# Gap-filling DRAM copies on the gpsimd queue split into small pieces and paced by the progress of the sync queue

A Trainium2 kernel in Tile, reviewed for correctness before it was run.

## The reference

~~~python
import numpy as np
def setup_inputs():
    batch, length, dim = (32, 4096, 256)
    window_size = 64
    stride = 32
    return {'x': np.random.randn(batch, length, dim).astype(np.float32), 'window_size': window_size, 'stride': stride}
def reference(x: np.ndarray, window_size: int, stride: int) -> np.ndarray:
    batch, length, dim = x.shape
    n_windows = (length - window_size) // stride + 1
    result = np.zeros((batch, n_windows, window_size, dim), dtype=np.float32)
    for i in range(n_windows):
        start = i * stride
        result[:, i] = x[:, start:start + window_size].copy()
    return result
import numpy as _np_drawn
_drawn = setup_inputs
def setup_inputs():
    _np_drawn.random.seed(210685406)
    return _drawn()
~~~

## The kernel before

This version passed the check below.

~~~python
from contextlib import ExitStack
import concourse.bass as bass
import concourse.tile as tile
from concourse import mybir
from concourse._compat import with_exitstack
DIRECT, IN, OUT = 32768, 16384, 16384
class Copier:
    def __init__(self, x, out, B, L, D, W, S, n_win):
        assert W == 2 * S and L % S == 0
        self.x, self.out = x, out
        self.B = B
        self.blk = S * D
        self.nb = L // S
        self.nw = n_win
    def xap(self, block, dims):
        return bass.AP(self.x.tensor, self.x.offset + block * self.blk, dims)
    def oap(self, half_window, dims):
        return bass.AP(self.out.tensor, self.out.offset + half_window * self.blk, dims)
    def windows(self, q, b, w0, n, half=None, piece=DIRECT):
        blk = self.blk
        row = [1, 2 * blk if half is None else blk]
        h = half or 0
        return q.dma_start(
            out=self.oap((b * self.nw + w0) * 2 + h, [[2 * blk, n], row]),
            in_=self.xap(b * self.nb + w0 + h, [[blk, n], row]),
            max_dma_last_dim=piece,
        )
    def load(self, q, t, b, c, rows):
        p, step, n, unit = rows
        return q.dma_start(
            out=t[p : p + (n - 1) * step + 1 : step, :],
            in_=self.xap(b * self.nb + c + p // unit, [[step // unit * self.blk, n], [1, self.blk]]),
            max_dma_last_dim=IN,
        )
    def store(self, q, t, b, c, rows, half):
        p, step, n, unit = rows
        w = b * self.nw + c + p // unit - half
        return q.dma_start(
            out=self.oap(2 * w + half, [[2 * step // unit * self.blk, n], [1, self.blk]]),
            in_=t[p : p + (n - 1) * step + 1 : step, :],
            max_dma_last_dim=OUT,
        )
class Staging:
    def __init__(self, c, tc, pool, dtype, items, bufs):
        self.c, self.items = c, items
        self.tiles = [pool.tile([128, c.blk], dtype, name=f"xb{i}") for i in range(bufs)]
        self.loaded = [tc.alloc_semaphore(f"loaded{i}") for i in range(bufs)]
        self.stored = [tc.alloc_semaphore(f"stored{i}") for i in range(bufs)]
        self.spilt = tc.alloc_semaphore("spilt")
        self.ended = tc.alloc_semaphore("ended")
        self.count = {sem: 0 for sem in (*self.loaded, *self.stored, self.spilt, self.ended)}
        self.after_load, self.after_store = {}, {}
    def issue(self, dma, sem):
        dma.then_inc(sem, 16)
        self.count[sem] += 16
    def load(self, q, g):
        i = g % len(self.tiles)
        b = self.items[g]
        if self.count[self.stored[i]]:
            q.wait_ge(self.stored[i], self.count[self.stored[i]])
        parts = [(k, 4, 32, 1) for k in range(4)] if g == 0 else [(0, 1, 128, 1)]
        for rows in parts:
            self.issue(self.c.load(q, self.tiles[i], b, 0, rows), self.loaded[i])
        self.after_load[g] = self.count[self.loaded[i]]
    def put(self, q, g, part, half, sem):
        k, n = part
        i = g % len(self.tiles)
        self.issue(self.c.store(q, self.tiles[i], self.items[g], 0, (k, n, 128 // n, 1), half), sem)
    def store(self, q, g):
        i = g % len(self.tiles)
        q.wait_ge(self.loaded[i], self.after_load[g])
        for half in (0, 1):
            n = 2 if (2 * g + half) % 4 < 2 else 1
            for k in range(n):
                self.put(q, g, (k, n), half, self.stored[i])
        self.after_store[g] = self.count[self.stored[i]]
    def store_pair(self, q, g):
        for k in (g, g + 1):
            q.wait_ge(self.loaded[k % len(self.tiles)], self.after_load[k])
        even, odd = (0, 2), (1, 2)
        for k, part, half in ((g, even, 1), (g, odd, 0), (g + 1, odd, 0), (g + 1, even, 1)):
            self.put(q, k, part, half, self.spilt)
        self.put(q, g, even, 0, self.ended)
        q.wait_ge(self.spilt, self.count[self.spilt])
        for k, part, half in ((g + 1, even, 0), (g, odd, 1), (g + 1, odd, 1)):
            self.put(q, k, part, half, self.ended)
    def wait_stored(self, q, g):
        if g in self.after_store:
            q.wait_ge(self.stored[g % len(self.tiles)], self.after_store[g])
        else:
            q.wait_ge(self.spilt, self.count[self.spilt])
    def run(self, q):
        bufs = len(self.tiles)
        for first in range(0, len(self.items), bufs):
            group = range(first, min(first + bufs, len(self.items)))
            for g in group:
                self.load(q, g)
            pair = group[-1] == len(self.items) - 1
            for g in group[:-2] if pair else group:
                self.store(q, g)
            if pair:
                self.store_pair(q, group[-2])
@with_exitstack
def kernel_body(
    ctx: ExitStack,
    tc: tile.TileContext,
    x: bass.AP,
    window_size: bass.AP,
    stride: bass.AP,
    out: bass.AP,
):
    nc = tc.nc
    W, S = int(window_size), int(stride)
    B, L, D = x.shape
    n_win = (L - W) // S + 1
    assert out.shape == (B, n_win, W, D)
    c = Copier(x, out, B, L, D, W, S, n_win)
    staged = [1, 4, 7, 10, 13, 16, 19, 22, 24, 26, B - 3, B - 2]
    place = {b: g for g, b in enumerate(staged)}
    direct = [b for b in range(B) if b not in staged]
    pool = ctx.enter_context(tc.tile_pool(name="xb", bufs=1))
    st = Staging(c, tc, pool, x.dtype, staged, 6)
    ring_d, ring_s, ring_r = nc.sync, nc.scalar, nc.gpsimd
    done = tc.alloc_semaphore("done")
    rest = tc.alloc_semaphore("rest")
    back = tc.alloc_semaphore("back")
    total = {done: 0, rest: 0, back: 0}
    def count(dma, sem):
        dma.then_inc(sem, 16)
        total[sem] += 16
    def blocks(part):
        for b, w, half in part:
            count(c.windows(ring_d, b, w, 16, half), done)
    def remainder(i, b, w, n, half=None, piece=DIRECT):
        count(c.windows(ring_r, b, w, n, half, piece), back if i == len(direct) - 4 and n == 15 else rest)
    first, last = 48, B - 1
    halves = [(b, w + (15 if w >= first else 0), half) for b in direct for w in range(0, 112, 16) for half in (0, 1)]
    spoilt = {(b + d, 0 if d > 0 else c.nw - 16, 0 if d > 0 else 1): g for b, g in place.items() for d in (1, -1) if b + d in direct}
    halves = [h for h in halves if h not in spoilt]
    spoilt = sorted(spoilt, key=spoilt.get)
    with tc.tile_critical():
        st.run(ring_s)
        for i, b in enumerate(direct[:-1]):
            if i in (12, 15):
                remainder(i, last, first, 2, int(i > 12), DIRECT // 2)
            if i == len(direct) - 2:
                remainder(i, last, first + 2, 13)
            remainder(i, b, first, 15, piece=DIRECT // 2 if i in (0, 1, 2, 6) else DIRECT)
        ring_r.drain()
        blocks(halves[:1])
        ring_d.wait_ge(back, 16)
        blocks(halves[1:])
        for h in spoilt:
            b = h[0] + (-1 if h[1] == 0 else 1)
            st.wait_stored(ring_d, place[b])
            blocks([h])
        total[st.ended] = st.count[st.ended]
        for sem, n in total.items():
            ring_d.wait_ge(sem, n)
_INS = ['x', 'window_size', 'stride']
_OUTS = [((32, 127, 64, 256), 'float32')]
_NUMBERS = {'window_size': 64, 'stride': 32}
def kernel(**inputs):
    import numpy as _np
    import concourse.bacc as _bacc
    import concourse.tile as _tile
    from concourse import mybir as _mybir
    from concourse.bass_utils import run_bass_kernel_spmd as _run
    nc = _bacc.Bacc("TRN2", target_bir_lowering=False, num_devices=1)
    arrays, args = {}, []
    for name in _INS:
        if name in _NUMBERS:
            args.append(_NUMBERS[name])
            continue
        a = _np.ascontiguousarray(inputs[name])
        if a.dtype.kind in "iu":
            a = a.astype(_np.int64)
        arrays[f"in_{name}_dram"] = a
        args.append(nc.dram_tensor(f"in_{name}_dram", a.shape, _mybir.dt.from_np(a.dtype), kind="ExternalInput").ap())
    for i, (shape, dtype) in enumerate(_OUTS):
        dt = _mybir.dt.from_np(_np.dtype(dtype))
        args.append(nc.dram_tensor(f"out_{i}_dram", shape, dt, kind="ExternalOutput").ap())
    with _tile.TileContext(nc) as tc:
        kernel_body(tc, *args)
    r = _run(nc, [arrays], core_ids=[0])
    got = tuple(r.results[0][f"out_{i}_dram"] for i in range(len(_OUTS)))
    return got[0]
~~~

## The change

The change cuts the fifteen-window middle copies of each direct batch but the last into five-window pieces, and for batch 31 cuts the 13-window copy into 5, 5 and 3 windows and the two two-window half copies into four single-block copies, to balance the load over the DMA engines. The pieces are released gradually: before each one but the first, gpsimd waits until the sync queue's block copies have advanced by a matching share. The former hold on the sync queue, the `back` semaphore, goes away. Every fourth block copy on sync uses smaller descriptors.

~~~diff
--- before.py
+++ after.py
@@ -122,35 +122,40 @@
     st = Staging(c, tc, pool, x.dtype, staged, 6)
     ring_d, ring_s, ring_r = nc.sync, nc.scalar, nc.gpsimd
     done = tc.alloc_semaphore("done")
     rest = tc.alloc_semaphore("rest")
-    back = tc.alloc_semaphore("back")
-    total = {done: 0, rest: 0, back: 0}
+    total = {done: 0, rest: 0}
     def count(dma, sem):
         dma.then_inc(sem, 16)
         total[sem] += 16
-    def blocks(part):
+    def blocks(part, piece=DIRECT):
         for b, w, half in part:
-            count(c.windows(ring_d, b, w, 16, half), done)
-    def remainder(i, b, w, n, half=None, piece=DIRECT):
-        count(c.windows(ring_r, b, w, n, half, piece), back if i == len(direct) - 4 and n == 15 else rest)
+            count(c.windows(ring_d, b, w, 16, half, piece), done)
     first, last = 48, B - 1
     halves = [(b, w + (15 if w >= first else 0), half) for b in direct for w in range(0, 112, 16) for half in (0, 1)]
     spoilt = {(b + d, 0 if d > 0 else c.nw - 16, 0 if d > 0 else 1): g for b, g in place.items() for d in (1, -1) if b + d in direct}
     halves = [h for h in halves if h not in spoilt]
     spoilt = sorted(spoilt, key=spoilt.get)
+    rows = [(b, first + r, 5, None) for b in direct[:-1] for r in (0, 5, 10)]
+    rows += [(last, first + r, n, None) for r, n in ((2, 5), (7, 5), (12, 3))]
+    odd = [(last, first + r, 1, half) for r in (0, 1) for half in (0, 1)]
+    drip, engine = [], 0
+    for i, part in enumerate(rows):
+        if engine == 4 and i >= len(rows) * (5 - len(odd)) // 6 and odd:
+            drip.append(odd.pop(0))
+            engine += 1
+        drip.append(part)
+        engine = (engine + part[2]) % 16
+    assert not odd
     with tc.tile_critical():
         st.run(ring_s)
-        for i, b in enumerate(direct[:-1]):
-            if i in (12, 15):
-                remainder(i, last, first, 2, int(i > 12), DIRECT // 2)
-            if i == len(direct) - 2:
-                remainder(i, last, first + 2, 13)
-            remainder(i, b, first, 15, piece=DIRECT // 2 if i in (0, 1, 2, 6) else DIRECT)
+        for i, (b, w, n, half) in enumerate(drip):
+            if i:
+                ring_r.wait_ge(done, 16 * (len(halves) * i // len(drip)))
+            count(c.windows(ring_r, b, w, n, half), rest)
         ring_r.drain()
-        blocks(halves[:1])
-        ring_d.wait_ge(back, 16)
-        blocks(halves[1:])
+        for i, h in enumerate(halves):
+            blocks([h], DIRECT if i % 4 != 2 else DIRECT // 2)
         for h in spoilt:
             b = h[0] + (-1 if h[1] == 0 else 1)
             st.wait_stored(ring_d, place[b])
             blocks([h])
~~~

## The check

The check is the build for the chip, then a run in the instruction-level simulator with its race detector on. The run must end, and the outputs must be finite and agree with the reference within bounds. The ways it can end:

A. it passes
B. a data race: two accesses to the same memory (SBUF, PSUM or DRAM) that nothing orders, a PSUM bank conflict among them
C. a semaphore race: a wait that different increments can meet, or an increment or clear that is not ordered with a wait and can change what the wait sees
D. deadlock or hang: instructions wait on each other for ever, whether the build finds the cycle, the simulator stops, or the run times out
E. NaN or inf turns up in an output or on the way
F. wrong values: finite, but they differ from the reference by more than the check allows
G. a read of memory that was never written or still holds another tile's data, or an access out of bounds
H. the build refuses the kernel: no space, an operand or instruction that the hardware rules do not allow, or a check of the builder such as low-precision accumulation
I. the chip stops the program with an error

## The review, before the run

**Coverage of the output.** There are 20 direct batches and `last` is 31.
- `halves` covers windows 0–47 and 63–126, so windows 48–62 are left for gpsimd.
- `rows` gives 19 × 3 pieces of five windows at 48, 53 and 58. For batch 31 it gives 50–54, 55–59 and 60–62.
- `odd` gives windows 48 and 49 of batch 31, each in two halves.
- Nothing is missing and nothing overlaps.

**The build-time `assert not odd`.** `rows` has 60 entries and the thresholds are 10, 20, 30 and 40. Tracing `engine` in steps of 5 mod 16, with +1 per insertion, it equals 4 with the threshold met at i = 20, 23, 42 and 45. All four odd pieces are placed, so `drip` has 64 entries and the assertion holds.

**DRAM write conflicts.** The staged stores spill into window 0 half 0 of the next batch and window 126 half 1 of the previous one. Those blocks are still removed from `halves` (280 − 22 = 258) and rewritten after `st.wait_stored(ring_d, place[b])`. The gpsimd pieces touch only windows 48–62. Removing `ring_d.wait_ge(back, 16)` removes pacing, not a data dependency. No data race found.

**Staging semaphores.** These are unchanged. `loaded[i]` and `stored[i]` are waited on at their full count before the same semaphore is used again. `spilt` and `ended` are kept apart so that the wait inside the pair never sees a partial stream.

**Deadlock.** The largest gpsimd wait is 16 × (258 × 63 // 64) = 16 × 253 = 4048. Sync issues all 258 block copies without waiting on anything, so `done` reaches 4128 from those alone. Sync waits on `rest` (64 × 16 = 1024) only at the end. There is no cycle.

**Shapes and descriptors.** A half row with `DIRECT // 2` was already used for the two-window remainder. A one-window AP, `[[2*blk, 1], [1, blk]]`, is new but ordinary. SBUF use is unchanged, and pure copies raise no numeric concern.

**The `done` semaphore (least trust).** Before the change, `done` was waited on once, at its final total. Now gpsimd runs `ring_r.wait_ge(done, 16 * (len(halves) * i // len(drip)))` at 63 intermediate values: 64 at i = 1, 128 at i = 2, and so on.

On the other side, `blocks([h], ...)` issues 258 DMAs back to back, each with `dma.then_inc(sem, 16)` on that one semaphore. No wait separates them.

When gpsimd waits for 64, the fifth, sixth and later copies may already be in flight and adding to the count. The Trainium skill's DMA page says each DMA's 16 is made of separate per-engine increments. It also says completion is not FIFO per issuing engine, and that two DMAs in flight on one semaphore can satisfy a wait meant for the first. So 64 need not mean the first four copies have landed. Different increments can meet the wait.

No data depends on this wait, since it only paces traffic, so output values would be right on any interleaving. A detector that checks semaphore waits for a determined set of increments does not need a data dependency to object.

The old code points the same way. It gave one gpsimd DMA its own semaphore, `back`, so that sync could wait mid-stream, and it separated `spilt` from `ended`. The new code drops that discipline. It would pass only if the detector treats same-queue DMAs as completing in order, or ignores waits that guard no data.

Chances: A 17%, B 3%, C 74%, D 2%, E 0%, F 1%, G 0%, H 2%, I 1%.

Forecast: C

## The result

The version failed with a semaphore race.

~~~text
SemaphoreRace: Pool (I-140) waits for semaphore $114 done >= 64, which can be met by SP (I-266) (incremented it to 16), SP (I-267) (incremented it to 32), SP (I-268) (incremented it to 48), SP (I-269) (incremented it to 64) and also by SP (I-292) (incremented it to 432), SP (I-293) (incremented it to 448), SP (I-294) (incremented it to 464), SP (I-295) (incremented it to 480): on hardware the wait may pass after either.
~~~

## The repair

A later version passed the same check. Against the failing version:

~~~diff
--- before.py
+++ after.py
@@ -127,9 +127,9 @@
     def count(dma, sem):
         dma.then_inc(sem, 16)
         total[sem] += 16
-    def blocks(part, piece=DIRECT):
+    def blocks(part, piece=DIRECT, sem=done):
         for b, w, half in part:
-            count(c.windows(ring_d, b, w, 16, half, piece), done)
+            count(c.windows(ring_d, b, w, 16, half, piece), sem)
     first, last = 48, B - 1
     halves = [(b, w + (15 if w >= first else 0), half) for b in direct for w in range(0, 112, 16) for half in (0, 1)]
     spoilt = {(b + d, 0 if d > 0 else c.nw - 16, 0 if d > 0 else 1): g for b, g in place.items() for d in (1, -1) if b + d in direct}
@@ -146,15 +146,19 @@
         drip.append(part)
         engine = (engine + part[2]) % 16
     assert not odd
+    marks = [tc.alloc_semaphore(f"mark{i}") for i in range(len(drip) - 1)]
+    at = [len(halves) * (i + 1) // len(drip) for i in range(len(marks))]
+    total.update({sem: 0 for sem in marks})
     with tc.tile_critical():
         st.run(ring_s)
         for i, (b, w, n, half) in enumerate(drip):
             if i:
-                ring_r.wait_ge(done, 16 * (len(halves) * i // len(drip)))
+                ring_r.wait_ge(marks[i - 1], 16)
             count(c.windows(ring_r, b, w, n, half), rest)
         ring_r.drain()
         for i, h in enumerate(halves):
-            blocks([h], DIRECT if i % 4 != 2 else DIRECT // 2)
+            sem = marks[at.index(i)] if i in at else done
+            blocks([h], DIRECT if i % 4 != 2 else DIRECT // 2, sem)
         for h in spoilt:
             b = h[0] + (-1 if h[1] == 0 else 1)
             st.wait_stored(ring_d, place[b])
~~~

## Which parts matter

Each of these was run through the same check:

- only the part of the repair at lines 130 to 132 (from `def blocks(part, piece=DIRECT):`) of the failing version: failed with a semaphore race, as before
- only the part of the repair at lines 149 to 149 (from `with tc.tile_critical():`) of the failing version: failed with a semaphore race, as before
- the repair without its part at lines 153 to 153 (from `ring_r.wait_ge(done, 16 * (len(halves) * i // len(drip)))`) of the failing version: failed with a semaphore race, as before
- the repair without its part at lines 157 to 157 (from `blocks([h], DIRECT if i % 4 != 2 else DIRECT // 2)`) of the failing version: deadlocked ("DeadlockException: Deadlock detected! / simulate(): machine quiescent with 5 timeline(s) still parked — deadlock: /   core 0 I-140: parked on SemWait { wait: SyncWait { sync_type: semaphore, id: 116, ant_name: Some("mark0"), wait_mode: sem_ge_imm, wait_value: Some(16), wait_reg: None }, receive_overhead_ns: 8 }")

## Why

**The fault.** One semaphore, `done`, counts every block copy that sync issues, and gpsimd now waits on intermediate values of it. The waiter is `ring_r.wait_ge(done, 16 * (len(halves) * i // len(drip)))`. The incrementers are the 258 copies from `blocks([h], DIRECT if i % 4 != 2 else DIRECT // 2)` and, after them, the 22 from `blocks([h])` in the `spoilt` loop, which all end in `dma.then_inc(sem, 16)` with `done`. No wait stands between one of the 258 copies and the next.

**The arithmetic.** `len(halves)` is 280 − 22 = 258 and `len(drip)` is 60 + 4 = 64. At i = 1 the wait asks for 16 × (258 // 64) = 64, the value in the tool's message for Pool (I-140).

In program order the first four copies, I-266 to I-269, bring `done` to 16, 32, 48 and 64. The message also lists I-292 to I-295, at 432 to 480. Those values make them the 27th to 30th copies (432 / 16 = 27). They need nothing from the first four, and sync may issue them before gpsimd's wait has passed. Any four copies' worth of increments satisfies 64, so the value does not say which copies have landed. The other 62 waits have the same form; the tool reported only this one.

Before the change, `done` was awaited once, at its final total, where every increment is needed. The one mid-stream wait between the two queues used `back`, which a single DMA incremented.

**The repair.** It allocates 63 semaphores, `mark0` to `mark62`. Each rides on one sync copy, through `sem = marks[at.index(i)] if i in at else done`. Gpsimd waits with `ring_r.wait_ge(marks[i - 1], 16)`.

The entries of `at` run from 4 to 253 in steps of four or five, so they are distinct and below 258. Each mark receives exactly one increment of 16, and only that copy can meet its wait. This cures the ambiguity rather than hiding it, since each wait now has one meaning.

The pacing meaning shifts slightly. The first wait used to ask for four copies' worth; now it asks for the fifth copy, `halves[4]`, to land.

**What the part runs decide.**
- The new `sem` parameter of `blocks` alone, or the allocation of the marks alone, leaves the race, because neither touches the wait.
- The repair without the changed gpsimd wait still races on `done`.
- The repair without the changed sync call deadlocks. In code order, gpsimd's loop with its wait on `marks[0]` comes first, and the sync loop that should increment it comes later. That loop then sends every copy to `done`, so I-140 stays parked on `mark0`, which nothing raises.

So the changed wait and the changed increment are needed together. The parameter and the allocation are what those two lines use; the repair without either of them was not run. `total.update({sem: 0 for sem in marks})` lets `count` tally the marks and makes sync wait for the marked copies at the end.

The passing version keeps the windows in `drip`, the `odd` pieces, the `DIRECT // 2` descriptors and the `spoilt` loop, so none of them had to change.

**Not settled.** The message does not show why the tool chose I-292 to I-295 as the second set rather than nearer copies such as I-270. Whether fewer marks, or holding sync back at each step, would also pass was not run.

## On a chip

The Trainium skill's DMA page says that copies in flight on one semaphore can fill each other's count and that completion is not FIFO per issuing engine, so the wait could pass on a chip before the first four copies have landed. By the code this would only disturb the pacing: the gpsimd pieces read `x` and write windows 48–62, which no sync copy writes, and the end still waits for every total. No chip run is shown.

## The review in hindsight

The review was right on both letter and place. The deciding step was to set the 63 intermediate waits against 258 unseparated increments of one semaphore, and to compute the first wait as 64: "Different increments can meet the wait." It then refused to let the lack of a data dependency close the question: "A detector that checks semaphore waits for a determined set of increments does not need a data dependency to object." The run confirms this, with the predicted value 64 in the message.

The review named the fifth, sixth and later copies as the rivals, and the tool's 27th to 30th are among the later ones. The mechanism is the same, and the message does not say why that set was picked. It also read the old `back` semaphore and the split of `spilt` from `ended` as signs of a discipline the change dropped, and the repair restores that discipline with one semaphore per awaited copy.

## What to carry to other kernels

When a change adds a wait on an intermediate value of a semaphore, list every DMA that increments it and ask whether later ones can be in flight before the earlier ones have landed. If they can, the value does not identify which copies landed, and here the check rejected it even though the wait only paces traffic. Options to check are a semaphore for each awaited DMA, a wait on the shared one at its full total, or, as with `loaded[i]` and `stored[i]`, issuing nothing further on it until the count so far has been met. Move the increment and the wait together: changing the wait alone deadlocked here, and changing the increment alone left the race.
